# A change to a kernel

A Trainium2 kernel in raw Bass. Each change is traced through the code before it is run; then its result is given, and at the end why.

## The inputs

From the reference program:

~~~python
D_MODEL = 1024
BATCH = 1
SEQ = 512
DEPTH = 2
HEAD_DIM = 64
N_TOK_HEADS = 12
TOK_W = N_TOK_HEADS * HEAD_DIM
N_MEM_HEADS = 4
MEM_W = N_MEM_HEADS * HEAD_DIM
MIX_W = TOK_W + MEM_W
N_MEM = 256
Q_BLOCK = 128
DECAY_LORA = 64
AAA_LORA = 64
GATE_LORA = 128
RWKV_SHIFT_W = 3 * TOK_W + DECAY_LORA + AAA_LORA + GATE_LORA
RWKV_IN_W = RWKV_SHIFT_W + MEM_W
FOX_IN_W = 4 * TOK_W + N_TOK_HEADS + MEM_W
N_EXPERTS = 64
TOP_K = 6
D_EXPERT = 256
D_SHARED = 256
ROUTED_SCALE = 2.5
EXPERT_BLOCK = 128
N_FOX_LAYERS = (DEPTH + 1) // 2
N_RWKV_LAYERS = DEPTH // 2
DEEPNORM_ALPHA = (2 * DEPTH) ** 0.25
DEEPNORM_BETA = (8 * DEPTH) ** -0.25
LN_EPS = 1e-5
GN_EPS = 64e-5
kernel_name = 'hybrid_fox_rwkv7_memxattn_moe_deepnorm'
~~~

The reference program's inputs, by name, type and shape:

~~~text
x: float32 [1, 512, 1024]
mem: float32 [1, 256, 1024]
mem_ln_g: float32 [1024]
mem_ln_b: float32 [1024]
w_mem_kv: float32 [1024, 512]
fox_w_in: float32 [1, 1024, 3340]
fox_b_f: float32 [1, 12]
rwkv_w_in: float32 [1, 1024, 2816]
rwkv_mu: float32 [1, 2560]
rwkv_w0: float32 [1, 768]
rwkv_w2: float32 [1, 64, 768]
rwkv_a0: float32 [1, 768]
rwkv_a2: float32 [1, 64, 768]
rwkv_g2: float32 [1, 128, 768]
rwkv_k_k: float32 [1, 768]
rwkv_k_a: float32 [1, 768]
rwkv_r_k: float32 [1, 12, 64]
rwkv_lnx_g: float32 [1, 768]
rwkv_lnx_b: float32 [1, 768]
w_out: float32 [2, 1024, 1024]
ln1_g: float32 [2, 1024]
ln1_b: float32 [2, 1024]
w_router: float32 [2, 1024, 64]
router_bias: float32 [2, 64]
w_exp_gate: float32 [2, 64, 1024, 256]
w_exp_up: float32 [2, 64, 1024, 256]
w_exp_down: float32 [2, 64, 256, 1024]
w_sh_gate: float32 [2, 1024, 256]
w_sh_up: float32 [2, 1024, 256]
w_sh_down: float32 [2, 256, 1024]
ln2_g: float32 [2, 1024]
ln2_b: float32 [2, 1024]
~~~

## The kernel

This version passes the check below. Parts that the changes do not touch are left out, as marked.

~~~python
from contextlib import ExitStack
import numpy as np
import concourse.bass as bass
from concourse import mybir
F32, BF16, F16, I32, U32 = mybir.dt.float32, mybir.dt.bfloat16, mybir.dt.float16, mybir.dt.int32, mybir.dt.uint32
ALU, ACT, AX = mybir.AluOpType, mybir.ActivationFunctionType, mybir.AxisListType
P = 128
D = 1024
T = 512
NT = T // P
KD = D // P
DEPTH = 2
# ... lines 13 to 22 left out
PAIRS = E // 2
# ... lines 24 to 26 left out
MAX_PASSES = PAIRS + T * TOPK // SLOTS
NOBODY = 4096
PASS_STEPS = 2
WSLOTS = 3
# ... lines 31 to 48 left out
class Chain:
    def __init__(self, eng, sem, start=0):
        self.eng, self.sem, self.n = eng, sem, start
    def inc(self, ins):
        ins.then_inc(self.sem, 1)
        self.n = self.n + 1
        return ins
    def __call__(self, ins):
        self.inc(ins)
        self.eng.wait_ge(self.sem, self.n)
class Phase(ExitStack):
    def __init__(self, nc):
        super().__init__()
        self.nc, self.sems = nc, []
    def sem(self, name):
        self.sems.append(self.nc.alloc_semaphore(name=name))
        return self.sems[-1]
    def __exit__(self, *what):
        if what[0] is None:
# ... lines 68 to 70 left out
def wait_from(eng, sem, value):
    if not (isinstance(value, int) and value <= 0):
        eng.wait_ge(sem, value)
def constants(K, scope):
    nc = K.nc
    def sb(name, shape, dt=F32):
        return scope.enter_context(nc.sbuf_tensor(name, shape, dt))
    K.ident = sb("ident", [P, P])
    K.before = sb("before", [P, P], BF16)
    K.ident16 = sb("ident16", [P, P], BF16)
    K.causal = sb("causal", [P, P], BF16)
    K.upto = sb("upto_f32", [P, P])
    K.ones = sb("ones_f32", [P, P])
    K.heads = sb("heads", [P, P])
    K.masks4 = sb("masks4", [P, 4 * P], BF16)
    K.level = sb("level", [P, 7, P], BF16)
    K.blocks = sb("blocks", [P, P // BW, BW], BF16)
    K.ones16 = sb("ones16", [P, P], BF16)
    K.iota_e = sb("iota_e", [P, E])
    K.iota_s = sb("iota_s", [P, LEVELS, 2, SLOTS], F16)
    K.even = sb("even", [P, MAX_PASSES // 2])
    K.iota_j = sb("iota_j", [P, TOPK])
    K.levels = sb("levels", [P, EXTRA])
    K.rev_e = sb("rev_e", [P, E])
    K.rev_col = sb("rev_col", [P, 1])
    K.rank_at = sb("rank_at", [P, E])
    K.is_sorted = sb("is_sorted", [P, 1])
    K.fixed_rank = sb("fixed_rank", [P, 1])
    K.e_col16 = sb("e_col16", [P, 1], BF16)
    K.slot_cols = sb("slot_cols", [P, NT, PAIRS, 4], BF16)
    K.rank = sb("rank", [P, NT, E])
    K.gates = sb("gates", [P, NT, TOPK])
    K.plan_pair = sb("plan_pair", [1, MAX_PASSES + 4], I32)
    K.plan_level = sb("plan_level", [1, MAX_PASSES + 4], I32)
    K.plan_slot = sb("plan_slot", [1, MAX_PASSES + 4], I32)
    K.plan_turn = sb("plan_turn", [1, MAX_PASSES + 4], I32)
    K.plan_end = sb("plan_end", [1, PAIRS], I32)
    K.plan_turns = sb("plan_turns", [1, 1], I32)
    K.plan_expert = sb("plan_expert", [1, E], I32)
    scratch = sb("iota_scratch", [P, T // 2], I32)
    K.constants_made = scope.enter_context(nc.semaphore("constants_made"))
    ranked = K.rank_at[:, 4:E].rearrange("p (i j k) -> p i j k", i=ROUNDS, k=2)
    def make(pool):
        step = Chain(pool, K.constants_made)
        step.inc(pool.memset(K.ident[:], 0.0))
        step.inc(pool.memset(K.before[:], 1.0))
        step.inc(pool.memset(K.ones16[:], 1.0))
        step.inc(pool.memset(K.ident16[:], 0.0))
        step.inc(pool.memset(K.causal[:], 0.0))
        step.inc(pool.memset(K.upto[:], 1.0))
        step.inc(pool.memset(K.ones[:], 1.0))
        step.inc(pool.memset(K.rank[:], -1.0))
        step(pool.memset(K.slot_cols[:], 0.0))
        step.inc(pool.affine_select(out=K.ident[:], in_=K.ident[:], compare_op=ALU.not_equal, fill=1.0, base=0,
                                    pattern=[[-1, P]], channel_multiplier=1))
        K.ident_made = step.n
        step.inc(pool.affine_select(out=K.ident16[:], in_=K.ident16[:], compare_op=ALU.not_equal, fill=1.0, base=0,
                                    pattern=[[-1, P]], channel_multiplier=1))
        step.inc(pool.affine_select(out=K.causal[:], in_=K.causal[:], compare_op=ALU.is_ge, fill=-1e30, base=0,
                                    pattern=[[-1, P]], channel_multiplier=1))
        step.inc(pool.affine_select(out=K.upto[:], in_=K.upto[:], compare_op=ALU.is_ge, fill=0.0, base=0,
                                    pattern=[[1, P]], channel_multiplier=-1))
        step.inc(pool.affine_select(out=K.before[:], in_=K.before[:], compare_op=ALU.is_ge, fill=0.0, base=-1,
# ... lines 134 to 175 left out
        K.all_made = step.n
    return make
class FirstPass:
    def __init__(self, K, L, scope):
        def sb(name, shape, dt):
            return scope.enter_context(K.nc.sbuf_tensor(f"first_{name}{L}", shape, dt, side="right"))
        def sem(name):
            return scope.enter_context(K.nc.semaphore(f"first_{name}{L}"))
        self.K = K
        self.x = sb("x", [P, D], F32)
        self.onehot = sb("onehot", [P, NT, 2, SLOTS], BF16)
        self.tok_f, self.tok, self.ahead = sb("tok_f", [P, 1], F32), sb("tok", [P, 1], I32), sb("ahead", [P, 3], I32)
        self.cleared, self.onehot_made, self.slots_made, self.tok_made, self.index_made, self.gathered = (
            sem(n) for n in ("cleared", "onehot_made", "slots_made", "tok_made", "index_made", "gathered"))
        self.slots = K.banks[6][:, 0:4]
    def one_hot(self, dve):
        K = self.K
# ... lines 193 to 212 left out
        K = self.K
# ... lines 214 to 220 left out
class SharedExpert:
    def __init__(self, K, L):
        self.room, self.gate_room = ExitStack(), ExitStack()
        scope = self.room
        self.hidden = scope.enter_context(K.nc.sbuf_tensor(f"sh_h{L}", [P, 2, T], F32, side="right"))
        self.src = K.in_["w_sh_down"][L].rearrange("(j p) d -> p j d", p=P)
        self.first = FirstPass(K, L, self.room)
        self.gate = self.gate_room.enter_context(K.nc.sbuf_tensor(f"w_shg{L}", [P, KD * FE], F32, side="right"))
        self.gate_src = K.in_["w_sh_gate"][L].rearrange("(p k) f -> p (k f)", k=KD)
        self.bias = self.gate_room.enter_context(K.nc.sbuf_tensor(f"router_bias{L}", [P, 1, E], F32, side="right"))
        self.bias_src = K.in_["router_bias"][L:L + 1, :].broadcast_to([P, E])
        self.bias_loaded = scope.enter_context(K.nc.semaphore(f"router_bias{L}_loaded"))
        self.loaded = scope.enter_context(K.nc.semaphore(f"w_shd{L}_loaded"))
        self.gate_loaded = scope.enter_context(K.nc.semaphore(f"w_shg{L}_loaded"))
# ... lines 235 to 240 left out
def routed_experts_tables(K, L, shared):
    nc, X, XT, ident = K.nc, K.X, K.XT, K.ident
    B = K.banks
    with Phase(nc) as scope:
        def sb(name, shape, dt=F32):
            return scope.enter_context(nc.sbuf_tensor(f"{name}{L}", shape, dt))
# ... lines 247 to 273 left out
        turn = sb("turn", [P, MAX_PASSES // 2])
# ... lines 275 to 285 left out
        steps = sem("steps")
        with nc.Block() as block:
# ... lines 288 to 354 left out
            def _(dve):
                step = Chain(dve, steps)
# ... lines 357 to 361 left out
                for t in range(NT):
                    step(dve.max(top[:, t, :], choose[:, t, :]))
                    last = dve.max_index(top_at[:, t, :], top[:, t, :], choose[:, t, :])
                    step.inc(last)
                dve.wait_ge(steps, step.n)
# ... lines 367 to 369 left out
                for t in range(NT):
                    step.inc(dve.tensor_tensor(hot4[:, t], top_f[:, t, 0:TOPK].unsqueeze(2).to_broadcast([P, TOPK, E]),
                                               K.iota_e[:].unsqueeze(1).to_broadcast([P, TOPK, E]), ALU.is_equal))
                dve.wait_ge(steps, step.n)
                for t in range(NT):
                    step.inc(dve.tensor_tensor(hotw4[:, t], hot4[:, t], K.iota_j[:].unsqueeze(2).to_broadcast([P, TOPK, E]), ALU.mult))
                dve.wait_ge(steps, step.n)
# ... lines 377 to 380 left out
                step.inc(dve.tensor_copy(placeT[:], B[6][0:E, :]))
                step.inc(dve.scalar_tensor_tensor(key_row[:, FIXED:E], B[7][0:E, E + FIXED:2 * E], float(E), K.rev_e[0:E, FIXED:E], ALU.mult, ALU.add))
# ... lines 383 to 399 left out
                with nc.allow_low_precision(reason="multiples of 512 up to 2560 are exact in bfloat16"):
                    step.inc(dve.tensor_scalar(K.slot_cols[:, :, :, 2:4], at.rearrange("p t (i a) -> p t i a", a=2), float(T), -float(T), ALU.mult, ALU.add))
                dve.wait_ge(ranked, 1)
                for t in range(NT):
                    step.inc(dve.scalar_tensor_tensor(K.rank[:, t, 0:E], B[5][:, t * E:(t + 1) * E], 1.0, mask[:, t, :], ALU.add, ALU.mult))
                dve.wait_ge(steps, step.n)
# ... lines 406 to 414 left out
                step(dve.tensor_scalar(turn[:], K.even[:], end[:, PAIRS - 1:PAIRS], None, ALU.is_lt))
                step(dve.tensor_reduce(gsum[:, 0, :], turn[:], AX.X, ALU.add))
                step.inc(dve.tensor_copy(K.plan_turns[:], gsum[0:1, 0, :]))
                step(dve.scalar_tensor_tensor(gsum[:, 1, :], gsum[:, 0, :], 2.0, end[:, PAIRS - 1:PAIRS], ALU.mult, ALU.subtract))
                step(dve.tensor_scalar(end[:, PAD_PAIR:PAIRS], end[:, PAD_PAIR:PAIRS], gsum[:, 1, :], None, ALU.add))
                step.inc(dve.tensor_copy(K.plan_end[:], end[0:1, :]))
# ... lines 421 to 429 left out
                for t in range(NT):
                    step.inc(dve.tensor_tensor(hotw4[:, t], hot4[:, t], score[:, t, :].unsqueeze(1).to_broadcast([P, TOPK, E]), ALU.mult))
                dve.wait_ge(plan_turned, 1)
                for q, table in enumerate((K.plan_pair, K.plan_slot, K.plan_level, K.plan_turn)):
                    step.inc(dve.tensor_copy(table[:], B[4][0:1, q * P:q * P + MAX_PASSES + 4]))
                dve.wait_ge(steps, step.n)
# ... lines 436 to 444 left out
def load_expert(K, sp, L, e, slot, a, m, third=None):
# ... lines 446 to 449 left out
def expert_loop(K, L, shared, out=None, next_weights=None):
    nc, B, ident = K.nc, K.banks, K.ident
    with Phase(nc) as scope:
        def sb(name, shape, dt=F32):
            return scope.enter_context(nc.sbuf_tensor(f"{name}{L}", shape, dt))
# ... lines 455 to 463 left out
        xg = [first.x[:], xt_room[:, D:2 * D]]
        xt = [xt_room[:, (2 + s) * D:(3 + s) * D].rearrange("p (k t) -> p k t", k=KD) for s in range(2)]
        y = [xt_room[:, 0:D], sb("y1", [P, D])[:]]
# ... lines 467 to 481 left out
        steps = sem("steps")
# ... lines 483 to 489 left out
        def loads(turn, w):
            return turn * 32 + (K.w_base[w] + 32)
        def held(eng, value):
            return value if isinstance(value, int) else eng.to_reg(value)
        def loop(eng, body):
# ... lines 495 to 497 left out
            with eng.Fori(1, turns) as turn:
                for u in range(2):
                    body(turn * 2 + u, u)
# ... lines 501 to 532 left out
        def turn_x(pe, s, n):
            pe.wait_ge(gathered[s], through(n, s))
            xk = xg[s].rearrange("p (q k) -> p k q", k=KD)
            for k in range(KD):
                ins = pe.transpose(B[k // 4][:, (k % 4) * P:(k % 4 + 1) * P], xk[:, k, :], ident[:])
                if k % 4 == 3:
                    ins.then_inc(x_turned, 1)
        def keep_xt(eng, s, n, half):
            eng.wait_ge(x_turned, 2 * n + 1 + half)
            dst = xt_room[:, (2 + s) * D + half * 512:(2 + s) * D + half * 512 + 512]
# ... lines 543 to 546 left out
        def gate_up(pe, s, n, turn, w):
# ... lines 548 to 550 left out
            for m, done in ((0, gate_done), (1, gate_up_done)):
                pe.wait_ge((K.w_gate, K.w_up)[m][w], loads(turn, w))
# ... lines 553 to 575 left out
        def down(pe, n, turn, w):
            pe.wait_ge(K.w_dn[w], loads(turn, w))
# ... lines 578 to 580 left out
            for half in range(2):
                for j in range(2):
                    for a in range(2):
                        at = j * D + half * 512
# ... lines 585 to 603 left out
        with nc.Block() as block:
            @block.sync
            def _(sp):
# ... lines 607 to 631 left out
                with sp.Fori(0, turns) as turn:
                    for u in range(WSLOTS):
                        refill(turn * WSLOTS + u, u)
# ... lines 635 to 661 left out
            def _(pe):
                turn_x(pe, 0, 0)
                slot_rows(pe, 1, 1)
                def one_pass(n, u):
                    early = isinstance(n, int)
                    slot = None if early and n == 0 else entry(pe, K.plan_slot, n, WSLOTS - 1)
                    turn = 0 if early else entry(pe, K.plan_turn, n, PAIRS // WSLOTS)
                    def from_slot(w):
                        gate_up(pe, u, n, turn, w)
# ... lines 671 to 675 left out
                        down(pe, n, turn, w)
# ... lines 677 to 714 left out
            def _(dve):
                step = Chain(dve, steps)
# ... lines 717 to 723 left out
                def one_pass(n, u):
                    step = Chain(dve, steps, start + n * PASS_STEPS)
# ... lines 726 to 738 left out
class Combination:
    def __init__(self, K, L, scope, shared, out, next_weights, room):
        def sem(name):
            return scope.sem(f"combine{L}_{name}")
        self.K, self.shared, self.out, self.next_weights = K, shared, out, next_weights
        self.rows = K.arena.rearrange("p (t j d) -> p t j d", t=NT, j=TOPK)
        self.y = K.y_rows.rearrange("(j t p) d -> t p j d", j=TOPK, p=P)
        self.diagonal = room[:, 0, :].rearrange("p (t j q) -> p t j q", t=NT, j=BY_TENSOR)
        self.down_room = room[:, 3, :]
        self.loaded_v = [sem(f"rows_v{t}") for t in range(NT)]
        self.loaded_t = [sem(f"rows_t{t}") for t in range(NT)]
        self.added, self.diagonals, self.summed, self.scaled, self.y_stored = (
# ... lines 751 to 757 stand in the diff
        if self.next_weights is not None:
            self.next_weights.begin(sp)
    def load(self, sp):
        K, ln = self.K, self.ln
        sp.wait_ge(self.y_stored, 1)
        for t in range(NT):
            sp.dma_start(self.rows[:, t, BY_VECTOR:TOPK], self.y[t][:, BY_VECTOR:TOPK]).then_inc(self.loaded_t[t], 16)
            sp.dma_start(self.rows[:, t, 0:BY_VECTOR], self.y[t][:, 0:BY_VECTOR]).then_inc(self.loaded_v[t], 16)
        if self.out is not None:
            for t in range(NT):
                sp.wait_ge(ln.done, 2 * (t + 1))
                sp.dma_start(self.out[0, t * P:(t + 1) * P, :], K.X[:, t, :]).then_inc(K.out_stored, 16)
            sp.wait_ge(K.out_stored, 16 * NT)
    def products(self, pe):
        B, shared = self.K.banks, self.shared
# ... lines 773 to 784 left out
        for t in range(NT):
# ... lines 786 to 792 left out
            if self.tiles is not None and t:
                self.tiles.turn(pe, self.ln, t - 1)
        if self.tiles is not None:
            self.tiles.turn(pe, self.ln, NT - 1)
    def sums(self, dve):
        K, X, B = self.K, self.K.X, self.K.banks
        step = Chain(dve, self.added)
        for t in range(NT):
            dve.tensor_scalar_mul(X[:, t, :], X[:, t, :], ALPHA).then_inc(self.scaled, 1)
        for t in range(NT):
            dve.wait_ge(self.loaded_v[t], 16)
            dve.wait_ge(self.scaled, t + 1)
            for j in range(BY_VECTOR):
                step(dve.scalar_tensor_tensor(X[:, t, :], self.rows[:, t, j, :], K.gates[:, t, j:j + 1], X[:, t, :],
                                              ALU.mult, ALU.add))
# ... lines 808 to 815 stand in the diff
    def scale(self, act):
        K = self.K
        for t in range(NT):
            for j in range(BY_TENSOR):
                act.activation(self.diagonal[:, t, j, :], K.ident[:], ACT.Copy,
                               scale=K.gates[:, t, BY_VECTOR + j:BY_VECTOR + j + 1]).then_inc(self.diagonals, 1)
        for t in range(NT):
            self.ln.root(act, t)
            if self.tiles is not None and t:
                self.tiles.copy(act, t - 1)
        if self.tiles is not None:
            self.tiles.copy(act, NT - 1)
class LayerNorm:
    def __init__(self, K, scope, name, g, b, room=None):
        nc = K.nc
        self.src = (g, b)
        if room is not None:
            self.g, self.b = room[:, 0:D], room[:, D:2 * D]
        else:
            self.g = scope.enter_context(nc.sbuf_tensor(f"{name}_g", [P, D], F32))
            self.b = scope.enter_context(nc.sbuf_tensor(f"{name}_b", [P, D], F32))
        self.stats = scope.enter_context(nc.sbuf_tensor(f"{name}_stats", [P, 2, 6], F32))
        four = scope.enter_context(nc.sbuf_tensor(f"{name}_mv", [P, 4], F32))
        self.mv, self.eps, self.rstd = four[:, 0:2], four[:, 2:3], four[:, 3:4]
        self.loaded = scope.sem(f"{name}_loaded")
        self.steps = scope.sem(f"{name}_steps")
        self.normal = scope.sem(f"{name}_normal")
        self.rooted = scope.sem(f"{name}_rooted")
        self.done = scope.sem(f"{name}_done")
# ... lines 845 to 856 stand in the diff
        ins = dve.scalar_tensor_tensor(x, x, self.mv[:, 0:1], self.g[:], ALU.subtract, ALU.mult)
        ins.then_inc(self.normal, 1)
        dve.wait_ge(self.rooted, t + 1)
        step(dve.reciprocal(self.rstd, self.rstd))
        dve.wait_ge(self.normal, t + 1)
        dve.scalar_tensor_tensor(x, x, self.rstd, self.b[:], ALU.mult, ALU.add).then_inc(self.done, 2)
    def root(self, act, t):
# ... lines 864 to 880 stand in the diff
    def parts(self, t, half):
        dst = self.K.XT[:, 4 * half:4 * half + 4, t * P:(t + 1) * P]
        return dst, self.banks[2 * t + half][:].rearrange("p (q t) -> p q t", q=4)
    def copy(self, act, t):
        for half in range(2 if t < NT - 1 else 1):
            act.wait_ge(self.turned, 2 * t + half + 1)
            act.activation(*self.parts(t, half), ACT.Copy).then_inc(self.by_act, 1)
    def await_tile(self, eng, t):
        eng.wait_ge(self.by_act, min(2 * t + 2, 2 * NT - 1))
        if t == NT - 1:
            eng.wait_ge(self.by_dve, 1)
    def copy_last(self, dve):
        dve.wait_ge(self.turned, 2 * NT)
        dve.tensor_copy(*self.parts(NT - 1, 1)).then_inc(self.by_dve, 1)
class Turner:
    def __init__(self, K, scope, name, src, dst, n_tiles, n_blocks=KD, n_banks=4):
        self.n_banks = n_banks
        self.K, self.dst, self.n_tiles, self.n_blocks, self.src = K, dst, n_tiles, n_blocks, src
        self.turned = scope.sem(f"{name}_turned")
        self.by_act = scope.sem(f"{name}_by_act")
        self.by_dve = scope.sem(f"{name}_by_dve")
    def turn(self, pe):
        for k in range(self.n_blocks):
            if k >= 4:
                pe.wait_ge(self.by_dve if k % 2 else self.by_act, (k - 4) // 2 + 1)
            for t in range(self.n_tiles):
                last = pe.transpose(self.K.banks[k % self.n_banks][:, t * P:(t + 1) * P], self.src[:, t, k, :], self.K.ident[:])
            last.then_inc(self.turned, 1)
    def turn_by_tiles(self, pe, tile_loaded):
        for t in range(self.n_tiles):
            pe.wait_ge(tile_loaded[t], 16)
            for k in range(self.n_blocks):
                ins = pe.transpose(self.K.banks[k][:, t * P:(t + 1) * P], self.src[:, t, k, :], self.K.ident[:])
                if t == self.n_tiles - 1:
                    ins.then_inc(self.turned, 1)
    def copy_even(self, act):
        for k in range(0, self.n_blocks, 2):
            act.wait_ge(self.turned, k + 1)
            act.activation(self.dst[:, k, :], self.K.banks[k % self.n_banks][:, 0:self.n_tiles * P], ACT.Copy).then_inc(self.by_act, 1)
    def copy_odd(self, dve):
        for k in range(1, self.n_blocks, 2):
            dve.wait_ge(self.turned, k + 1)
            dve.tensor_copy(self.dst[:, k, :], self.K.banks[k % self.n_banks][:, 0:self.n_tiles * P]).then_inc(self.by_dve, 1)
    def await_block(self, eng, k):
        eng.wait_ge(self.by_dve if k % 2 else self.by_act, k // 2 + 1)
    def await_all(self, eng):
        eng.wait_ge(self.by_act, self.n_blocks // 2)
        eng.wait_ge(self.by_dve, self.n_blocks // 2)
WC = 256
def fox_layer(K, L, j, make_constants):
    nc, B, arena = K.nc, K.banks, K.arena
# ... lines 932 to 947 left out
    room = arena[:, at[0] - NT * D:at[0]]
    NM = NMEM // P
    M = room[:, 0:NM * D].rearrange("p (t d) -> p t d", t=NM)
    MT = room[:, NM * D:NM * D + KD * NMEM].rearrange("p (k t) -> p k t", k=KD)
    w_in = K.in_["fox_w_in"][j].rearrange("(p k) n -> p k n", k=KD)
    mem_room = ExitStack()
    K.k_memT = mem_room.enter_context(nc.sbuf_tensor("k_memT", [P, NMH // 2, NMEM], F32, side="right"))
    c_parts = mem_room.enter_context(nc.sbuf_tensor("c_parts", [P, NH // 2, T], BF16, side="right"))
    K.v_mem = mem_room.enter_context(nc.sbuf_tensor("v_mem", [P, NMEM // P, MEMW], F32, side="right"))
    with Phase(nc) as scope:
        def sb(name, shape, dt=F32):
            return scope.enter_context(nc.sbuf_tensor(name, shape, dt))
# ... lines 960 to 965 left out
        fl = room[0:NH, NM * D:NM * D + T]
# ... lines 967 to 970 left out
        turner = Turner(K, scope, "fox_turn", K.X[:].rearrange("p t (q k) -> p t k q", k=KD), K.XT, NT, n_banks=KD)
# ... lines 972 to 977 left out
        ln = LayerNorm(K, scope, "mem_ln", K.in_["mem_ln_g"].rearrange("(a d) -> a d", a=1),
                       K.in_["mem_ln_b"].rearrange("(a d) -> a d", a=1))
        mem_turner = Turner(K, scope, "mem_turn", M.rearrange("p t (q k) -> p t k q", k=KD), MT, NM)
# ... lines 981 to 1000 left out
        with nc.Block() as block:
            @block.sync
            def _(sp):
# ... lines 1004 to 1007 left out
                for n, (kind, c) in enumerate(chunks):
                    if n == 1:
                        sp.dma_start(M, K.in_["mem"][0].rearrange("(t p) d -> p t d", p=P)).then_inc(loaded_mem, 16)
                        ln.load(sp)
# ... lines 1012 to 1038 left out
            def _(pe):
# ... lines 1040 to 1058 left out
                for n, (kind, c) in enumerate(chunks):
# ... lines 1060 to 1067 left out
                    if n == MEM_AT + 1:
                        pe.wait_ge(kept_a, kept_by_act(MEM_AT))
                        pe.wait_ge(kept_d, MEM_AT)
                        pe.wait_ge(ln.done, 2 * NM)
                        pe.wait_ge(c_kept, 1)
                        mem_turner.turn(pe)
# ... lines 1074 to 1077 left out
                    for o in range(2):
                        bank = bank_of(n, o)
                        if kind == "K":
                            for k in range(KD):
                                last = pe.matmul(bank[:, 0:NMEM], w_mem[:, k, o * P:(o + 1) * P], MT[:, k, :],
                                                 start=(k == 0), stop=(k == KD - 1))
                        elif kind == "V":
                            for k in range(KD):
                                last = pe.matmul(bank[:, 0:MEMW], MT[:, k, o * P:(o + 1) * P], w_mem[:, k, MEMW:2 * MEMW],
                                                 start=(k == 0), stop=(k == KD - 1))
                        else:
                            for t in range(2):
                                for k in range(KD):
                                    tt = 2 * o + t
                                    last = pe.matmul(bank[:, t * WC:(t + 1) * WC], K.XT[:, k, tt * P:(tt + 1) * P], wc[n % NB][:, k, :],
                                                     start=(k == 0), stop=(k == KD - 1))
                        last.then_inc(made, 1)
            def keep(eng, n, o, is_act, kept):
                kind, c = chunks[n]
                eng.wait_ge(made, made_by(n) + 1 + o)
                bank = bank_of(n, o)
                if kind == "K":
                    out, src = K.k_memT[:, o, :], bank[:, 0:NMEM]
                elif kind == "V":
                    out, src = K.v_mem[:, o, :], bank[:, 0:MEMW]
                else:
                    out, src = v[:, 2 * o:2 * o + 2, c * WC:(c + 1) * WC], bank[:].rearrange("p (t c) -> p t c", t=2)
# ... lines 1105 to 1111 left out
            def join(dve, step, n):
# ... lines 1113 to 1117 left out
                step.inc(dve.tensor_tensor(c12, c12, m5, ALU.add))
                step.inc(dve.tensor_tensor(c21, c21, m4, ALU.add))
                dve.wait_ge(seeded, seeds + 4)
                step.inc(dve.tensor_tensor(c11, c11, m4, ALU.add))
                step(dve.tensor_tensor(c22, c22, m1, ALU.add))
                step.inc(dve.tensor_tensor(c11, c11, m5, ALU.subtract))
# ... lines 1124 to 1133 left out
            def _(act):
                turner.copy_even(act)
                for t in range(NM):
                    ln.root(act, t)
# ... lines 1138 to 1147 left out
                    if n == 0:
                        act.wait_ge(f_steps, 2)
                        act.activation(cT[:], cT[:], ACT.Exp, scale=-1.0).then_inc(f_act, 1)
                    if n == 1:
                        act.wait_ge(f_steps, 3)
                        act.activation(cT[:], cT[:], ACT.Ln).then_inc(f_act, 1)
            @block.vector
            def _(dve):
                step = Chain(dve, f_steps)
                turner.copy_odd(dve)
                turner.await_all(dve)
                for i, (one, two, op) in enumerate((((0, 1), (1, 1), ALU.subtract), ((1, 0), (0, 0), ALU.subtract), ((0, 0), (1, 1), ALU.add),
                                                    ((0, 0), (0, 1), ALU.add), ((1, 0), (1, 1), ALU.add))):
# ... lines 1161 to 1166 stand in the diff
                    if n in seven:
                        join(dve, join_step, n)
                    else:
                        keep(dve, n, 1, False, kept_d)
                    if n == MEM_AT:
                        mem_turner.copy_odd(dve)
                    if n == 0:
                        dve.wait_ge(f_made, 1)
                        step(dve.tensor_scalar(fl, B[0][0:NH, :], bf[:], None, ALU.add))
                        step(dve.scalar_tensor_tensor(cT[:], fl, -1.0, fl, ALU.mult, ALU.max))
                        dve.wait_ge(f_act, 1)
                        step(dve.tensor_scalar_add(cT[:], cT[:], 1.0))
                        dve.wait_ge(f_act, 2)
# ... lines 1180 to 1213 left out
class BlockSolver:
    def __init__(self, K, sems, name, heads):
        self.K, self.heads, self.name = K, heads, name
        self.rows = (heads.stop - heads.start) * NT * BLOCKS
        self.stored, self.loaded, self.steps, self.right_steps, self.solved = (
            sems.sem(f"solver_{x}{name}") for x in ("stored", "loaded", "steps", "right_steps", "solved"))
        self.parts = 1
    def take_room(self, scope, n_room=None):
        def sb(n, size):
            return scope.enter_context(self.K.nc.sbuf_tensor(f"solver_{n}{self.name}", [P, size], F32, side="right"))
        size = BW * BW
        self.n_room = sb("n", size)[:] if n_room is None else n_room
# ... lines 1226 to 1241 left out
    def solve(self, eng):
        return self.solve_columns(eng, self.steps, self.term, 0, BW)
    def solve_left(self, eng):
        return self.solve_columns(eng, self.steps, self.term, 0, RIGHT_AT)
    def solve_right(self, eng):
        return self.solve_columns(eng, self.right_steps, self.right_term, RIGHT_AT, BW)
    def solve_columns(self, eng, steps, term_room, first, end):
        step = Chain(eng, steps)
# ... lines 1250 to 1264 left out
class Bases:
    def __init__(self, K, R, sems):
        self.K, self.R = K, R
        self.loaded = [sems.sem(f"base_loaded{c}") for c in range(NT)]
        self.turned, self.made = sems.sem("base_turned"), sems.sem("base_made")
# ... lines 1270 to 1274 left out
    def turn(self, dve, c):
        dve.wait_ge(self.loaded[c], 16)
        for g in range(GROUPS):
            last = dve.transpose(self.K.XT[:, GROUPS + g, c * P:(c + 1) * P], self.K.XT[:, g, c * P:(c + 1) * P])
        last.then_inc(self.turned, 1)
# ... lines 1280 to 1289 left out
def attention(K, L, scope, pairs, d, w_out, solvers=None, bases=None, first_chunk=None):
    nc, B = K.nc, K.banks
    def sb(nm, shape, dt=F32):
        return scope.enter_context(nc.sbuf_tensor(f"att{L}_{nm}", shape, dt))
# ... lines 1294 to 1307 left out
    steps = sem("steps")
# ... lines 1309 to 1314 left out
    def sync(sp):
        if solvers is not None:
# ... lines 1317 to 1326 left out
    def gpsimd(pool):
        if bases is not None:
# ... lines 1329 to 1336 left out
    def tensor(pe):
        def scores(n):
# ... lines 1339 to 1344 left out
            if kind == "tok":
                for rows, bank in halves:
                    pe.matmul(bank[:, 0:w], d["qT"][rows, i, t * P:(t + 1) * P], d["kT"][rows, i, 0:w],
                              start=True, stop=False, skip_group_check=True)
                for rows, bank in halves:
                    pe.matmul(bank[:, 0:w], K.ones16[rows, :], d["bias"][rows, i, 0:w], start=False, stop=False, skip_group_check=True)
                for rows, bank in halves:
                    pe.matmul(bank[:, t * P:(t + 1) * P], K.ident16[:], K.causal[:], start=False, stop=True, skip_group_check=True).then_inc(scored, 1)
            else:
                for rows, bank in halves:
                    pe.matmul(bank[:, 0:w], d["qmT"][rows, i, t * P:(t + 1) * P], K.k_memT[rows, i, :], start=True, stop=True).then_inc(scored, 1)
        def turn(n):
            pe.wait_ge(normed, n + 1)
            if n >= 2:
                pe.wait_ge(kept, n - 1)
            for b in range(n_blocks(n)):
                last = pe.transpose(B[4 + n % 2][:, b * P:(b + 1) * P], prob[n % BUFS][:, b * P:(b + 1) * P], K.ident[:])
            last.then_inc(turned, 1)
# ... lines 1363 to 1377 left out
        if bases is not None:
            pe.wait_ge(K.mem_back, 32)
        for n in range(N + AHEAD + 2 + NT):
# ... lines 1381 to 1386 left out
            if AHEAD <= n < N + AHEAD:
                turn(n - AHEAD)
        if first_chunk is not None:
# ... lines 1390 to 1392 left out
    def scalar(act):
        for n in range(N + AHEAD):
# ... lines 1395 to 1401 left out
            if solvers is not None and 1 <= n <= N:
# ... lines 1403 to 1415 left out
        if first_chunk is not None:
            first_chunk.keep(act)
    def vector(dve):
        step = Chain(dve, steps)
# ... lines 1420 to 1427 left out
        pieces = solvers[1].solve_left(dve) if solvers is not None else iter(())
        for n in range(N + 1):
# ... lines 1430 to 1438 left out
            if n >= 1:
# ... lines 1440 to 1442 left out
                if solvers is not None:
# ... lines 1444 to 1458 left out
        if bases is not None:
# ... lines 1460 to 1463 left out
class OutWeights:
    places = ()
    def __init__(self, K, scope, L):
        self.src = K.in_["w_out"][L].rearrange("(k p) n -> p k n", p=P)
        self.tile = scope.enter_context(K.nc.sbuf_tensor(f"w_out{L}", [P, KD, D], F32))
        self.loaded = scope.enter_context(K.nc.semaphore(f"w_out{L}_loaded"))
# ... lines 1470 to 1473 left out
class LateOutWeights:
# ... lines 1475 to 1477 left out
    def __init__(self, K, scope, L, first_six, last_two):
        self.K = K
        self.src = K.in_["w_out"][L].rearrange("(k p) n -> p k n", p=P)
        self.first_six, self.last_two = first_six, last_two
        self.loaded = {k: scope.enter_context(K.nc.semaphore(f"w_out{L}_rows{k}_loaded")) for k in (6, 0, 2, 4)}
    def load_two(self, eng, k):
        room, at = (self.last_two, k - 6) if k >= 6 else (self.first_six, k)
        eng.dma_start(room[:, at:at + 2, :], self.src[:, k:k + 2, :]).then_inc(self.loaded[k], 16)
    def part(self, k, n):
        room, at = (self.last_two, k - 6) if k >= 6 else (self.first_six, k)
        return room[:, at, n * 512:(n + 1) * 512]
    def await_two(self, pe, k):
        pe.wait_ge(self.loaded[k], 16)
    def product(self, pe, t, n, k):
        return pe.matmul(self.K.banks[self.BANKS[2 * t + n]][:], self.K.XT[:, k, t * P:(t + 1) * P], self.part(k, n),
                         start=(k == self.ORDER[0]), stop=(k == self.ORDER[-1]))
def output_projection(K, L, w_out, shared, tiles_ready=0):
    nc, B, X = K.nc, K.banks, K.X
# ... lines 1496 to 1502 stand in the diff
        router_loaded = scope.sem(f"outp{L}_router_loaded")
        made, added = (scope.sem(f"outp{L}_{n}") for n in ("made", "added"))
        with nc.Block() as block:
            @block.sync
            def _(sp):
                ln.load(sp)
                sp.dma_start(router, K.in_["w_router"][L].rearrange("(p k) e -> p k e", k=KD)).then_inc(router_loaded, 16)
                shared.load(sp)
                for slot, a, m in free:
                    load_expert(K, sp, L, 2 * slot + a, slot, a, m)
                if later:
                    sp.wait_ge(made, 2 * (NT - tiles_ready))
                for slot, a, m in later:
                    load_expert(K, sp, L, 2 * slot + a, slot, a, m)
                for t in range(NT):
                    sp.wait_ge(ln.done, 2 * t + 2)
                    sp.dma_start(K.x_rows[t * P:(t + 1) * P, :], X[:, t, :]).then_inc(K.x_stored, 16)
            @block.tensor
            def _(pe):
                def logits(t):
                    tiles.await_tile(pe, t)
                    if t == 0:
                        pe.wait_ge(router_loaded, 16)
                    for k in range(KD):
                        for rows in (slice(0, P // 2), slice(P // 2, P)):
                            pe.matmul(B[2][rows, t * E:(t + 1) * E], K.XT[:, k, t * P + rows.start:t * P + rows.stop], router[:, k, :],
                                      start=(k == 0), stop=(k == KD - 1))
                if tiles_ready:
                    for t in range(tiles_ready, NT):
# ... lines 1532 to 1535 left out
                        if t == 2:
                            tiles.turn(pe, ln, 0)
                    pe.wait_ge(added, 3)
                else:
                    pe.wait_ge(w_out.loaded, 16)
                    for t in range(NT):
                        for n in range(2):
                            i = 2 * t + n
                            if i >= 4:
                                pe.wait_ge(added, i - 3)
                            for k in range(KD):
                                last = pe.matmul(B[4 + i % 4][:], K.XT[:, k, t * P:(t + 1) * P], w_out.part(k, n),
                                                 start=(k == 0), stop=(k == KD - 1))
# ... lines 1549 to 1565 stand in the diff
                for t in range(NT):
                    for n in range(2):
                        i = 2 * t + n
                        if t >= tiles_ready:
                            dve.wait_ge(made, i + 1 - 2 * tiles_ready)
# ... lines 1571 to 1577 stand in the diff
TILES = TOKW // P
N_VEC = 20 + 5 * TILES
WBUFS = 2
IN_ORDER = (9, 0, 3, 6, 1, 4, 7, 2, 5, 8, 10)
MU, W0, A0, KK, KA, RK = 0, 20, 26, 32, 38, 44
GROUPS, GH = 3, 4
def rwkv_layer(K, L, j, finish_last):
    nc, B, arena = K.nc, K.banks, K.arena
    at = [0]
    def carve(parts, shape, start=None):
        n = int(np.prod(shape))
        s = at[0] if start is None else start
        if start is None:
# ... lines 1591 to 1594 left out
    R.bT_kT = carve(P, (6, D), at[0])
# ... lines 1596 to 1599 left out
    R.tiles = carve(P, (2 * TILES, T))
    qmT = carve(P, (NMH, T))[:, 0:NMH // 2]
    R.Tm = carve(P, (NH, HD), rk_at)
    R.Tm_W0 = carve(P, (2, D), rk_at)
# ... lines 1604 to 1612 left out
    with ExitStack() as outer:
        def sbo(name, shape, dt=F32):
            return outer.enter_context(nc.sbuf_tensor(f"rwkv_{name}", shape, dt))
# ... lines 1616 to 1620 left out
        with Phase(nc) as scope:
            def sb(name, shape, dt=F32):
                return scope.enter_context(nc.sbuf_tensor(f"rwkv_{name}", shape, dt))
# ... lines 1624 to 1643 left out
class RwkvWeights:
    def __init__(self, K, scope, R, j):
        flat, at = K.room_flat, [0]
        def carve(parts, n):
            at[0] += n
            return flat[0:parts, at[0] - n:at[0]]
        self.I, self.R, self.j = K.in_, R, j
        self.src = K.in_["rwkv_w_in"][j].rearrange("(p k) n -> p k n", k=KD)
        self.tiles = [carve(P, KD * P).rearrange("p (k n) -> p k n", k=KD) for s in range(WBUFS)]
        R.w2a2, R.lo, self.rows = carve(P, TOKW), carve(P, T), carve(N_VEC, P)
        R.vec, R.one_ka = carve(P, N_VEC), carve(P, TILES)
        self.loaded = [scope.sem(f"rin_loaded{s}") for s in range(WBUFS)]
        self.small = scope.sem("rin_small")
    def load(self, sp, n):
        col = WC * IN_ORDER[n // 2] + P * (n % 2)
        sp.dma_start(self.tiles[n % WBUFS], self.src[:, :, col:col + P]).then_inc(self.loaded[n % WBUFS], 16)
# ... lines 1660 to 1671 left out
def rwkv_inputs(K, R, j, weights, qmT, solvers, sems):
    nc, B = K.nc, K.banks
    with ExitStack() as scope:
        def sb(name, shape, dt=F32):
            return scope.enter_context(nc.sbuf_tensor(f"rin_{name}", shape, dt))
        def sem(name):
            return sems.sem(f"rin_{name}")
        wc, loaded, small = weights.tiles, weights.loaded, weights.small
# ... lines 1680 to 1691 left out
        tiles = [R.tiles[:, s, :] for s in range(12)]
        r, k, v, ew, ea, sq = tiles[0:3], tiles[3:6], tiles[6:8], tiles[8:10], tiles[10:12], R.sq[:, 0, :]
        made, copied, mixed, steps, vec_t, vec_k, zeroed, bent, gated = (
            sem(n) for n in ("made", "copied", "mixed", "steps", "vec_t", "vec_k", "zeroed", "bent", "gated"))
# ... lines 1696 to 1714 left out
        with nc.Block() as block:
# ... lines 1716 to 1822 left out
            def _(act):
# ... lines 1824 to 1855 left out
                def root(i):
                    act.wait_ge(ssd, i + 1)
                    wait_from(act, norm, i)
                    act.activation(nrm[:], side(i)[:], ACT.Sqrt).then_inc(rooted, 1)
# ... lines 1860 to 1863 left out
                for i in range(TILES):
                    b = base(i)
                    for at, what in ((b, sigmoids), (b + 3, exponents), (b + 4, root), (b + 6, keep_v), (b + 8, keep_diagonal)):
# ... lines 1867 to 1879 left out
            def _(dve):
                step = Chain(dve, steps)
# ... lines 1882 to 1893 left out
                def sums(i):
# ... lines 1895 to 1898 left out
                    for c in range(NT):
                        w = ew[s][:, c * P:(c + 1) * P]
                        step.inc(dve.tensor_tensor_scan(Sx[s][:, c, 1:P + 1], w, w, 0.0, ALU.add, ALU.bypass))
                    dve.wait_ge(steps, step.n)
                    middle, end = Sx[s][:, :, P // 2], Sx[s][:, :, P]
                    step.inc(dve.tensor_scalar_mul(mid[s][:, 0, :], middle, C0))
                    step.inc(dve.tensor_scalar_mul(mid[s][:, 1, :], middle, -C0))
# ... lines 1906 to 1945 left out
def rwkv_chunks(K, R, j, bases, solvers, attend, w_out):
    nc, B = K.nc, K.banks
    with Phase(nc) as scope:
        def sb(name, shape, dt=F32):
            return scope.enter_context(nc.sbuf_tensor(f"rck_{name}", shape, dt))
# ... lines 1951 to 1984 left out
        def tile_of(banks, i):
            return B[banks[i // 4]][:, (i % 4) * P:(i % 4 + 1) * P]
        def part_of(banks, o):
            return B[banks[o]][:, 0:(4, 2)[o] * P]
# ... lines 1989 to 2004 left out
        def by_block(bank, h, rows):
            return B[bank][rows, h * BW:(h + 1) * BW]
        def by_half(banks, h, rows):
            return B[banks[h // HALF_H]][rows, (h % HALF_H) * HD:(h % HALF_H + 1) * HD]
        def half_of(banks, o, rows):
            return B[banks[o]][rows, 0:HALF_H * HD].rearrange("p (h k) -> p h k", h=HALF_H)
        def blocks_of(bank, rows):
            return B[bank][rows, 0:NH * BW].rearrange("p (h k) -> p h k", h=NH)
# ... lines 2013 to 2038 left out
        def a_products(pe, n, at):
# ... lines 2040 to 2046 left out
            if A_BEFORE[at] is not None:
# ... lines 2048 to 2089 left out
        def first_masks(dve, bases):
# ... lines 2091 to 2093 left out
            bases.turn(dve, 0)
            for at in range(NH // 4, NH // 2):
                keep_a(dve, 0, at)
            for c in range(1, NT):
                bases.turn(dve, c)
# ... lines 2099 to 2119 left out
        with nc.Block() as block:
# ... lines 2121 to 2166 left out
            def _(pe):
# ... lines 2168 to 2233 left out
                def y(c):
                    pe.wait_ge(u_even, c + 1)
                    pe.wait_ge(u_odd, c + 1)
                    for _, half in parts:
                        tiles = range(half.start, half.stop)
                        for i in tiles:
# ... lines 2240 to 2245 left out
                        for i in tiles if c else ():
# ... lines 2247 to 2355 left out
            def _(act):
# ... lines 2357 to 2378 left out
                def root(c):
                    act.wait_ge(var_made, c + 1)
                    wait_from(act, spread, c)
                    act.activation(rstd[:], B[OUT[0]][0:NH, 0:P], ACT.Sqrt, bias=eps[:]).then_inc(rooted, 1)
# ... lines 2383 to 2385 left out
                for c in range(NT):
# ... lines 2387 to 2399 left out
                    if c:
                        root(c - 1)
# ... lines 2402 to 2408 left out
                root(NT - 1)
# ... lines 2410 to 2493 left out
def shared_state(nc, scope, ins):
    def sb(name, shape, dt=F32):
        return scope.enter_context(nc.sbuf_tensor(name, shape, dt))
    def sem(name):
        return scope.enter_context(nc.semaphore(name))
    K = Names()
    K.nc, K.in_ = nc, ins
    K.banks = [scope.enter_context(nc.psum_tensor(f"bank{i}", [P, 512], F32)) for i in range(8)]
    K.X = sb("X", [P, NT, D])
    K.XT = sb("XT", [P, KD, T])
    K.Xk = K.X[:].rearrange("p t (q k) -> p t k q", k=KD)
    K.W = sb("W", [P, 2, 2, 3, KD * FE])
    K.arena = K.W[:].rearrange("p a b c d -> p (a b c d)")
    K.room = sb("room", [P, 2, KD * FE])
    K.room_flat = K.room[:].rearrange("p a n -> p (a n)")
    K.k_kept = nc.dram_tensor("k_kept", [P, NMH // 2, NMEM], F32).ap()
    K.v_kept = nc.dram_tensor("v_kept", [P, NMEM // P, MEMW], F32).ap()
    K.mem_stored, K.mem_back = sem("mem_stored"), sem("mem_back")
    K.x_rows = nc.dram_tensor("x_rows", [T, D], F32).ap()
    K.y_rows = nc.dram_tensor("y_rows", [TOPK * T, D], F32).ap()
    K.blocks_in = nc.dram_tensor("blocks_in", [NH, NT, BLOCKS, BW, BW], F32).ap()
    K.blocks_out = nc.dram_tensor("blocks_out", [NT, BLOCKS, BW, NH, BW], F32).ap()
    K.solved_stored = sem("solved_stored")
    K.w_gate = [sem(f"w_gate{s}") for s in range(WSLOTS)]
    K.w_up = [sem(f"w_up{s}") for s in range(WSLOTS)]
    K.w_dn = [sem(f"w_dn{s}") for s in range(WSLOTS)]
    K.x_stored, K.out_stored = sem("x_stored"), sem("out_stored")
    return K
def decoder_trunk(nc, ins, out):
    with ExitStack() as scope:
        K = shared_state(nc, scope, ins)
        make_constants = constants(K, scope)
        for L in range(DEPTH):
# ... lines 2527 to 2538 left out
def kernel(**inputs):
# ... lines 2540 to 2549 left out
    out = nc.dram_tensor("out_dram", (1, T, D), F32, kind="ExternalOutput").ap()
# ... lines 2551 to 2553 left out
~~~

## The check

Each version is built for the chip and then run in the instruction-level simulator with its race detector on. The run must end, and the outputs must be finite and agree with the reference within bounds. A version can fail by a data race, a semaphore race, a deadlock, NaN or inf, wrong values, a read of memory that it has not written, or a refusal by the build. The simulator fills memory that was never written with NaN and refuses most reads of bytes that still belong to an earlier tile.

## Change 1, to the kernel above

~~~diff
--- before.py
+++ after.py
@@ -751,7 +751,7 @@
             sem(n) for n in ("added", "diagonals", "summed", "scaled", "y_stored"))
         self.ln = LayerNorm(K, scope, f"ln2_{L}", K.in_["ln2_g"][L:L + 1, :], K.in_["ln2_b"][L:L + 1, :],
                             room[:, 1:3, :].rearrange("p a n -> p (a n)"))
-        self.tiles = TileTurner(K, scope, f"combine_tiles{L}", K.banks) if out is None else None
+        self.tiles = TileTurner(K, scope, f"combine_tiles{L}", K.banks, 2 * NT) if out is None else None
     def load_early(self, sp):
         self.shared.load_down(sp, self.down_room)
         self.ln.load(sp)
@@ -808,8 +808,8 @@
             for half in range(2):
                 dve.wait_ge(self.summed, 2 * t + half + 1)
                 x = X[:, t, half * 512:(half + 1) * 512]
-                step.inc(dve.tensor_tensor(x, x, B[2 * t + half][:], ALU.add))
-            dve.wait_ge(self.added, step.n)
+                step(dve.tensor_tensor(x, x, B[2 * t + half][:], ALU.add))
+                self.ln.half_stats(dve, x, t, half)
             self.ln.normalize(dve, X[:, t, :], t)
         if self.tiles is not None:
             self.tiles.copy_last(dve)
@@ -845,12 +845,15 @@
     def load(self, eng):
         for dst, src in zip((self.g, self.b), self.src):
             eng.dma_start(dst[:], src.broadcast_to([P, D])).then_inc(self.loaded, 16)
+    def half_stats(self, dve, half, t, n):
+        ins = dve.bn_stats(self.stats[:, n, :], half)
+        if n == 1:
+            ins.then_inc(self.steps, 1)
     def normalize(self, dve, x, t):
-        step = Chain(dve, self.steps, t * 3)
+        step = Chain(dve, self.steps, t * 3 + 1)
         if t == 0:
             dve.memset(self.eps, LN_EPS)
-        dve.bn_stats(self.stats[:, 0, :], x[:, 0:512])
-        step(dve.bn_stats(self.stats[:, 1, :], x[:, 512:D]))
+        dve.wait_ge(self.steps, t * 3 + 1)
         step(dve.bn_aggr(self.mv, self.stats[:].rearrange("p a b -> p (a b)")))
         if t == 0:
             dve.wait_ge(self.loaded, 32)
@@ -864,17 +867,17 @@
         act.wait_ge(self.steps, 3 * t + 2)
         act.activation(self.rstd, self.mv[:, 1:2], ACT.Sqrt, bias=self.eps).then_inc(self.rooted, 1)
 class TileTurner:
-    def __init__(self, K, scope, name, banks):
-        self.K, self.banks = K, banks
+    def __init__(self, K, scope, name, banks, n_banks):
+        self.K, self.banks, self.n_banks = K, banks, n_banks
         self.turned = scope.sem(f"{name}_turned")
         self.by_act = scope.sem(f"{name}_by_act")
         self.by_dve = scope.sem(f"{name}_by_dve")
     def turn(self, pe, ln, t):
         pe.wait_ge(ln.done, 2 * t + 2)
-        if t:
-            pe.wait_ge(self.by_act, 2 * t)
         for half in range(2):
-            bank = self.banks[2 * t + half]
+            n = 2 * t + half
+            bank = self.banks[n]
+            wait_from(pe, self.by_act, n + 1 - self.n_banks)
             for q in range(4):
                 last = pe.transpose(bank[:, q * P:(q + 1) * P], self.K.Xk[:, t, 4 * half + q, :], self.K.ident[:])
             last.then_inc(self.turned, 1)
@@ -1161,6 +1164,8 @@
                     dve.tensor_tensor(sum_x[i], x_part(*one), x_part(*two), op).then_inc(x_summed, 1)
                 dve.wait_ge(loaded_mem, 16)
                 for t in range(NM):
+                    for n in range(2):
+                        ln.half_stats(dve, M[:, t, n * 512:(n + 1) * 512], t, n)
                     ln.normalize(dve, M[:, t, :], t)
                 join_step = Chain(dve, joins)
                 for n, (kind, c) in enumerate(chunks):
@@ -1496,7 +1501,7 @@
     with Phase(nc) as scope:
         ln = LayerNorm(K, scope, f"ln1_{L}", K.in_["ln1_g"][L:L + 1, :], K.in_["ln1_b"][L:L + 1, :], K.W[:, 1, 1, 2, :])
         router = K.W[:, 1, 1, 1, 0:KD * E].rearrange("p (k e) -> p k e", k=KD)
-        tiles = TileTurner(K, scope, f"outp_tiles{L}", [B[0], B[1]] * NT)
+        tiles = TileTurner(K, scope, f"outp_tiles{L}", [B[0], B[1], B[7 if tiles_ready else 3]] * NT, 3)
         places = [(slot, a, m) for slot in range(2) for m in range(3) for a in range(2) if (slot, a, m) not in LAST_PLACES]
         later = [place for place in places if place in w_out.places]
         free = [place for place in places if place not in later]
@@ -1549,17 +1554,20 @@
                             last.then_inc(made, 1)
                         if t == 2:
                             tiles.turn(pe, ln, 0)
-                logits(0)
-                for t in range(1, NT):
+                for t in range(1, NT - 1):
                     tiles.turn(pe, ln, t)
-                    logits(t)
+                    logits(t - 1)
+                logits(NT - 2)
+                tiles.turn(pe, ln, NT - 1)
+                logits(NT - 1)
             @block.scalar
             def _(act):
-                for t in range(NT):
+                for t in range(NT - 1):
                     ln.root(act, t)
-                    if t == NT - 2:
-                        tiles.copy(act, 0)
-                for t in range(1, NT):
+                tiles.copy(act, 0)
+                tiles.copy(act, 1)
+                ln.root(act, NT - 1)
+                for t in range(2, NT):
                     tiles.copy(act, t)
             @block.vector
             def _(dve):
@@ -1571,7 +1579,8 @@
                         xs = X[:, t, n * 512:(n + 1) * 512]
                         bank = B[w_out.BANKS[i] if tiles_ready else 4 + i % 4]
                         dve.scalar_tensor_tensor(xs, xs, ALPHA, bank[:], ALU.mult, ALU.add).then_inc(added, 1)
-                    dve.wait_ge(added, 2 * t + 2)
+                        dve.wait_ge(added, i + 1)
+                        ln.half_stats(dve, xs, t, n)
                     ln.normalize(dve, X[:, t, :], t)
                 tiles.copy_last(dve)
 C0 = float(np.exp(-0.5))
~~~

### Trace

1. The diff, hunk by hunk.
 - Combination: `TileTurner` gets `n_banks` = 2 * NT = 8, over all of `K.banks`.
 - `sums`: each half's add becomes `step(...)`, followed by `half_stats`; the joint wait goes.
 - LayerNorm: the two `bn_stats` move into `half_stats`, whose second call increments `steps`; `normalize` starts its Chain at 3t + 1.
 - TileTurner: the wait on `by_act` becomes per bank.
 - Fox: two `half_stats` calls precede each memory `normalize`.
 - `output_projection`: three rotating banks, B0, B1 and B7 or B3; PE and ACT orders change; the DVE waits on `added` per half and calls `half_stats`.

2. Count of `steps`. Per tile, `half_stats(n=1)` adds 1, `bn_aggr` adds 1 and `reciprocal` adds 1. At t=0 these give 1, 2, 3; at t=1, 4, 5, 6; at t=3, 10, 11, 12. `Chain(dve, self.steps, t * 3 + 1)` waits for 3t+2 after `bn_aggr` and 3t+3 after `reciprocal`, and `root` waits for `3 * t + 2`. All agree. The next tile's `half_stats` follows the wait for 3t+3, so no early increment can meet a wait of the earlier tile.

3. Is `stats` complete when `bn_aggr` reads it? Call n=0 carries no increment; call n=1 does. The Trainium skill says the VectorE queue is strict FIFO, but also that its drain does not make a same-engine read-after-write safe without a semaphore. Here `dve.wait_ge(self.steps, t * 3 + 1)` stands before `bn_aggr`, and n=0 is the earlier VectorE instruction in that FIFO. The overwrite for tile t+1 comes after the wait on `bn_aggr`. Closed.

4. Does ACT see `eps`? `dve.memset(self.eps, LN_EPS)` now comes after both statistics at t=0, and before `bn_aggr`. ACT waits for steps >= 2, which only `bn_aggr`, behind the memset in the FIFO, brings about. The memset writes column 2 of `four`, `bn_aggr` columns 0:2: no overlap. ACT writes column 3.

5. Are the statistics taken from finished X? In `sums`, `step(...)` waits for its own add, then `half_stats(dve, x, t, half)` reads it. In the projection, add number i raises `added` to i+1 and `dve.wait_ge(added, i + 1)` follows. Trips: i=0 waits 1, i=3 waits 4, i=7 waits 8; only the DVE adds to it. The PE's waits `i - 3` see the same counts. The in-place normalization is behind the waits on both statistics. In fox, M is read after `loaded_mem` reaches 16, in two slices of 512 columns, as `normalize` did itself. Operands are F32 in SBUF, legal for VectorE.

6. Combination's lost wait. With `n_banks` = 8, the value is n + 1 - 8, from -7 to 0, so `wait_from` never waits. Did the old `by_act >= 2t` protect anything? Tile t's transposes write banks 2t and 2t+1, each used for one tile. Their prior contents are the sums for tile t, read by the DVE before `ln.done` reaches 2t+2, which `turn` still awaits. ACT reads banks of earlier tiles only. XT is written by the copies alone, in separate columns. Nothing is left unprotected.

7. Projection bank rotation. The list has 12 entries; n runs 0..7. Banks are 0, 1, third, 0, 1, third, 0, 1. Waits are n - 2: none for n=0,1,2; then by_act >= 1, 2, 3, 4, 5 for n=3..7. Bank n was last held by n-3, whose copy is ACT's copy number n-2. For n=5, the third bank was n=2, tile 1 half 0, the third copy: wait 3. For n=7, bank 1 was n=4, the fifth copy: wait 5. `parts` indexes `self.banks[2 * t + half]`, the same list, and `copy_last` reads n=7 in B1. Closed.

8. Is the third bank free? Without `tiles_ready`, products use `B[4 + i % 4]`, banks 4 to 7, and logits use B2; B3 is unused in the printed Block. With `tiles_ready`, B7 is first written by turn(1), after `ln.done >= 4`, hence after DVE reads for i=0..3. If `w_out.BANKS` puts 7 at i >= 4, turn(1) could overwrite an unread product. `BANKS` stands among lines left out. The existing `pe.wait_ge(added, 3)` ahead of the B2 logits and the early use of B0 and B1 are consistent with low banks for the first additions; the place of 7 cannot be settled. The branch deliberately separates B7 from B3, but that proves nothing by itself; the uncertainty remains.

9. Deadlock walk. PE: products with turn(0) after t=2, then turn(1), logits(0), turn(2), logits(1), logits(2), turn(3), logits(3). ACT: root 0, 1, 2, copy 0, copy 1, root 3, copy 2, copy 3.
 - turn(0) needs `ln.done` 2: tile 0's add and root(0), no copy.
 - turn(1), n=3, needs by_act 1: copy(0) follows root(2), which needs tile 2's products, issued earlier on the PE.
 - copy(1) needs turned 4, from turn(1). root(3) sits behind it and needs tile 3's products, issued before turn(1). So root(3) cannot be held by a PE instruction that waits on it.
 - turn(2) needs done 6 and by_act 2, 3; copies 0 and 1 give 4.
 - logits(2) needs by_act 6: copy(2), behind root(3), whose steps 11 come from the DVE.
 - turn(3) needs done 8 and by_act 4, 5. copy(3) gives by_act 7; the DVE's `copy_last` gets turned 8. logits(3) asks by_act 7 and by_dve 1. No cycle.

10. XT overwritten early? copy(0) writes tile 0's columns after turn(0), which the PE issues after the products of tile 0; the skill states matmuls complete in program order. Copy(1) and later ones follow turn(1), after all products. logits(t) reads only columns whose copies `await_tile` covers. B2 is never a rotating bank.

11. Weighing. Counts, bank reuse and order close on the printed lines. The riskiest new access is the transpose of tile 1 into B7 in the `tiles_ready` layer, guarded by `ln.done >= 4` and for reuse by `wait_from(pe, self.by_act, n + 1 - self.n_banks)`; its only doubt is an unprinted bank table. The forecast is a pass.

Verdict before the run: it passes the check (chance of passing: 87 in 100).

### Result

The version passed the check. It also gave the right result on a Trainium2 chip.

## Why change 1 passed

A near version deadlocked:

~~~text
DeadlockException: Deadlock detected!
simulate(): machine quiescent with 23 timeline(s) still parked — deadlock:
  core 0 I-1004: parked on SemWait { wait: SyncWait { sync_type: semaphore, id: 136, ant_name: Some("mem_ln_steps"), wait_mode: sem_ge_imm, wait_value: Some(2), wait_reg: None }, receive_overhead_ns: 8 }
  core 0 I-1143: parked on SemWait { wait: SyncWait { sync_type: semaphore, id: 136, ant_name: Some("mem_ln_steps"), wait_mode: sem_ge_imm, wait_value: Some(1), wait_reg: None }, receive_overhead_ns: 7 }
[cut]
~~~

From that version to this one:

~~~diff
--- before.py
+++ after.py
@@ -1165,4 +1165,6 @@
                 dve.wait_ge(loaded_mem, 16)
                 for t in range(NM):
+                    for n in range(2):
+                        ln.half_stats(dve, M[:, t, n * 512:(n + 1) * 512], t, n)
                     ln.normalize(dve, M[:, t, :], t)
                 join_step = Chain(dve, joins)
~~~

The change makes `normalize` depend on its callers. It no longer issues `bn_stats`. Its first wait is `dve.wait_ge(self.steps, t * 3 + 1)`, and the increment meeting that wait comes only from `half_stats` with `n == 1`. The easiest break is therefore a caller left unconverted.

The printed callers are `sums`, `output_projection` and the memory LayerNorm in `fox_layer`. Each now calls `half_stats` for n = 0 and 1 before `normalize`. In the fox loop the lines are `for n in range(2):` and `ln.half_stats(dve, M[:, t, n * 512:(n + 1) * 512], t, n)`.

The near version lacks exactly those two lines. Its message names `mem_ln_steps` parked at 1 and at 2. The wait for 1 is likely the Vector wait in `normalize` at t = 0; the wait for 2 is likely `act.wait_ge(self.steps, 3 * t + 2)` in `root`, fed by the `bn_aggr` behind the first wait. Nothing could raise the count from 0.

With the lines present, tile t yields 3t+1, 3t+2 and 3t+3, as the waits ask. The same wait also orders both `bn_stats` before `bn_aggr`; the Trainium skill's VectorE page says the drain does not make such a same-engine read safe. The rule of the deadlock comes from the code, confirmed by the message.

The trace in hindsight. Step 2 decided the semaphore counts: 1, 2, 3 at t = 0 and 10, 11, 12 at t = 3. It took the `half_stats` increment as given, though; step 1 listed the fox calls and step 5 checked only the data they read. No step said that each caller of `normalize` must supply that increment, which is the risk the near version shows.

Step 8 rested on the left-out table `w_out.BANKS` and left open whether B7 could still hold an unread product. The pass leaves no race there in the simulated run, and the chip's right result agrees; the table itself remains unprinted. Step 6 also relied on `products`, whose body is partly left out.

To carry over. When a change moves the instruction that increments a semaphore out of a shared method such as `normalize` while the method keeps the wait, list every caller and check that each issues the increment for its own semaphore before that wait.
